# A change to a kernel

A Trainium2 kernel in raw Bass. Each change is traced through the code before it is run; then its result is given, and at the end why.

## The inputs

From the reference program:

~~~python
D_MODEL = 1024
BATCH = 1
SEQ = 512
DEPTH = 1
MEM_LEN = 256
HEAD_DIM = 64
CONV_CH = D_MODEL // 4
ATTN_HEADS = (3 * D_MODEL // 4) // HEAD_DIM
ATTN_WIDTH = ATTN_HEADS * HEAD_DIM
MIX_WIDTH = CONV_CH + ATTN_WIDTH
IN_WIDTH = 2 * CONV_CH + 3 * ATTN_WIDTH
CONV_KERNEL = 31
DILATED_BRANCHES = ((128, 1), (512, 4), (2048, 16))
ROPE_THETA = 10000.0
MEM_HEADS = 4
MEM_HEAD_DIM = D_MODEL // MEM_HEADS
N_GROUPS = 4
EXPERTS_PER_GROUP = 8
N_EXPERTS = N_GROUPS * EXPERTS_PER_GROUP
TOP_K = 2
EXPERT_FF = D_MODEL // 2
DISPATCH_BLOCK = 256
NORM_EPS = 1e-6
LN_EPS = 1e-5
N_HEADS_ATTN = 8
D_ATTN = N_HEADS_ATTN * HEAD_DIM
Q_BLOCK = 128
D_SSM = D_MODEL // 2
SSM_GROUP = 16
N_SSM_GROUPS = D_SSM // SSM_GROUP
SSM_STATE = 64
DT_MIN = 1e-3
DT_MAX = 1e-1
N_EXPERT_GROUPS = 4
N_EXPERTS_2 = N_EXPERT_GROUPS * EXPERTS_PER_GROUP
D_EXPERT = D_MODEL // 4
D_IN_PROJ = 3 * D_ATTN + N_HEADS_ATTN + D_SSM + 2 * D_MODEL
EPS = 1e-6
NEG_INF = -1e30
_drawn_inputs = setup_inputs
def setup_inputs(seed=0):
    out = dict(first_inputs(seed))
    for name, value in second_inputs(seed + 1).items():
        if name != "x":
            out[name + "_2"] = value
    return out
def setup_inputs(seed=0):
    import zlib
    import numpy as np
    out = dict(_drawn_inputs(seed))
    spreads = {}
    factors = {'xattn_norm_g': 4.065,
     'mem_norm_g': 3.891,
     'b_router': 5.224,
     'norm_mix_g_2': 3.472,
     'q_norm_g_2': 8.0,
     'k_norm_g_2': 6.496,
     'ssm_A_re_2': 64.0,
     'ssm_B_re_2': 3.155,
     'ssm_B_im_2': 3.254,
     'b_router_group_2': 28.421,
     'b_router_expert_2': 17.942,
     'b_group': 3.398,
     'norm_ffn_g_2': 5.241}
    for name, (base, spread) in spreads.items():
        noise = np.random.default_rng([zlib.crc32(name.encode()), seed]).standard_normal(out[name].shape)
        drawn = base * np.exp(spread * noise) if base else spread * noise
        out[name] = __import__('jax').numpy.asarray(drawn.astype(out[name].dtype))
    for name, factor in factors.items():
        out[name] = (out[name] * factor).astype(out[name].dtype)
    return out
~~~

## The kernel

This version passes the check below. Parts that the changes do not touch are left out, as marked.

~~~python
import math
from contextlib import ExitStack
import numpy as np
import concourse.bass as bass
from concourse import mybir
P = 128
F32 = mybir.dt.float32
I32 = mybir.dt.int32
ACT = mybir.ActivationFunctionType
ALU = mybir.AluOpType
AX = mybir.AxisListType.X
D = 1024
SEQ = 512
T = SEQ // P
KD = D // P
# ... lines 16 to 23 left out
NE = 32
NG = 4
EG = NE // NG
SLOT = 64
NOV = 16
NPAIR = NE // 2 + NOV // 2
FF1 = 512
FF2 = 256
# ... lines 32 to 38 left out
EXPERT_RING = 6
WORK = 12288
# ... lines 41 to 70 left out
def shared_semaphores():
    shared = {}
# ... lines 73 to 81 left out
    for tag, n in (("a1", HEADS * T), ("n5", 0), ("x5", MEM_HEADS * T), ("n6", 0), ("n7", 0), ("f2", 8 * T), ("n9", 0)):
        if not n:
            for what, family, m in (("added", "masked", T if tag == "n7" else 2 * T), ("xa", "probs", T),
                                    ("hd", "pT", T), ("ha", "out", 1 if tag == "n7" else T)):
                shared[f"{tag}_{what}"] = (f"attn_{family}", counts.get(family, 0))
                counts[family] = counts.get(family, 0) + m
            continue
        for what in ("scores", "masked", "probs", "turned", "pT", "rden", "pv", "out"):
            if tag == "x5" and what in ("masked", "rden"):
                continue
            shared[f"{tag}_{what}"] = (f"attn_{what}", counts.get(what, 0))
            counts[what] = counts.get(what, 0) + (KD if tag == "x5" and what in ("pv", "out") else n)
    for family, tags in (("sum", (("g1", 24), ("m4", 12), ("r3", 8), ("q5", 8), ("r5", 8), ("u", 4), ("glu", 4),
                                  ("fox", 12), ("mx", 32), ("r8", 8))),
                         ("out", (("g1", 24), ("m4", 12), ("fox", 12)))):
        base = 0
        for tag, n in tags:
            shared[f"{tag}_{family}"] = (f"dense_{family}", base)
            base += n
    for what, n in (("gexp", 2), ("gshift", 1), ("hmid", 16 * T), ("logits", T), ("onehot", T), ("ranks", T + 1),
                    ("slots", 3), ("table", 2), ("xinit", 16 * T), ("egate", 1), ("gtab", 1), ("gslot", 1)):
        shared[f"{what}9"] = (f"{what}6", n)
    shared["wr9_in"] = ("wr6_in", 16)
    for g in range(NG):
        shared[f"yadd9_{g}"] = (f"yadd6_{g}", 16 * EG)
    for what, family, first, n in (("lt", "sp_exp", 3, T), ("lsum", "k_done", 4, T), ("rowtok", "sp_ang", 1, 1),
                                   ("planned", "sp_tab", 1, 1)):
        shared[f"{what}6"] = (family, first)
        shared[f"{what}9"] = (family, first + n)
    for what, n in (("up", NE), ("silu", NE), ("hready", NE), ("hturned", NE), ("hTready", NE), ("ysum", NE),
                    ("yready", NE), ("xturned", NE // 2), ("xready", NE // 2)):
# ... lines 113 to 120 stand in the diff
    return shared
SHARED = shared_semaphores()
def recycled_semaphores():
    names = [f"over6_{what}" for what in ("turned", "xready", "up_0", "up_1", "upsum", "silu", "hready", "hturned",
# ... lines 125 to 134 stand in the diff
RECYCLED = recycled_semaphores()
def build(nc, a, out):
    es = ExitStack()
    with es:
        def sb(name, shape, dt=F32):
            return es.enter_context(nc.sbuf_tensor(name, shape, dt))
        sems = {}
        def S(name):
            name = RECYCLED.get(name, name)
            name = SHARED.get(name, (name, 0))[0]
            if name not in sems:
                sems[name] = es.enter_context(nc.semaphore(name))
            return sems[name]
        def since(name):
            return SHARED.get(name, (name, 0))[1]
# ... lines 150 to 158 stand in the diff
        ident = sb("ident", [P, P])
        junk = sb("junk", [P, D])
        junk2 = spare[:, 0:D]
        st = sb("st", [P, 64])
        halves = sb("halves", [P, 16])
# ... lines 164 to 167 left out
        class Area:
            def __init__(self, start=0):
                self.at = start
            def take(self, *shape):
                n = int(np.prod(shape))
                v = work[:, self.at:self.at + n]
                self.at += n
                assert self.at <= WORK, self.at
                if len(shape) == 2:
                    v = v.rearrange("p (a b) -> p a b", a=shape[0])
                if len(shape) == 3:
                    v = v.rearrange("p (a b c) -> p a b c", a=shape[0], b=shape[1])
# ... lines 180 to 220 left out
        place = {}
# ... lines 222 to 262 left out
        def norm_act(tag, src, width, tiles, dst, gain, at=0, eps=EPS):
            for t in range(tiles):
                nc.scalar.activation(junk[:, 0:width], src(t), ACT.Square,
                                     accum_out=st[:, at + t:at + t + 1]).then_inc(S(tag + "_sumsq"), 1)
# ... lines 267 to 272 left out
        def norm_dve(tag, src, width, tiles, mid, dst, gain, at=0, eps=EPS):
# ... lines 274 to 286 left out
        def norm_pool(tag, tiles, at=0):
# ... lines 288 to 338 left out
        def stage1_pe(pe):
# ... lines 340 to 342 left out
            for g in range(16 + 2):
                if g < 16:
# ... lines 345 to 351 left out
                    wv = weight(f"in{f // 4}")
# ... lines 353 to 388 left out
        def stage1_act(act):
            act.wait_ge(S("x_in"), 16)
# ... lines 391 to 432 left out
        def stage1_dve(dve):
# ... lines 434 to 436 left out
            dve.sem_inc(S("halves_set"), 1)
# ... lines 438 to 441 left out
            dve.wait_ge(S("x_in"), 16)
# ... lines 443 to 517 left out
        def stage1_pool(pool):
            pool.wait_ge(S("halves_set"), 1)
# ... lines 520 to 651 left out
        def mem_act(act):
            act.wait_ge(S("mem_in"), 16)
# ... lines 654 to 665 left out
        def mem_dve(dve):
            dve.wait_ge(S("mem_in"), 16)
# ... lines 668 to 697 left out
        def s5_scalars_act(act):
            nc.scalar.activation(sc[:, 0, :], col("log_dt", 0, SS), ACT.Exp).then_inc(S("sp_exp"), 1)
            act.wait_ge(S("sp_ra"), 1)
# ... lines 701 to 703 left out
            nc.scalar.activation(sc[:, 5:7, :], sc[:, 5:7, :], ACT.Sin).then_inc(S("sp_sin"), 1)
            act.wait_ge(S("sp_tab"), 1)
            nc.scalar.activation(tab_cs, tab_cs, ACT.Sin).then_inc(S("tab_sin"), 1)
        def s5_scalars_dve(dve):
# ... lines 708 to 713 left out
            dve.sem_inc(S("sp_ra"), 1)
# ... lines 715 to 746 left out
            dve.wait_ge(S("sp_sin"), 1)
# ... lines 748 to 778 left out
        def s5_matrices_pool(pool):
# ... lines 780 to 788 left out
            pool.dma_start(raw_bc, a["ssm_bc"]).then_inc(S("bc_in"), 16)
# ... lines 790 to 796 left out
            pool.wait_ge(S("bc_in"), 16)
# ... lines 798 to 860 left out
            for q in range(4):
                if q:
                    pool.wait_ge(S("k_done"), q)
                for c in range(2):
                    pool.dma_start(Hq[:, :, c, :], by_quad(Hm)[:, q, :, 288 * c:288 * c + 256]).then_inc(S("hq_in"), 16)
# ... lines 866 to 869 left out
        def s5_turn_pe(pe, n):
# ... lines 871 to 876 left out
            if n % 4 == 3:
                q = n // 4
                pe.wait_ge(S("hq_in"), 32 * (q + 1))
# ... lines 880 to 887 left out
        def s5_turned_act(act, n):
# ... lines 889 to 892 left out
            nc.scalar.copy(junk[:, PAIR * (n % 2):PAIR * (n % 2) + PAIR], ps[:, 6, :]).then_inc(S("gt_out"), 1)
            act.wait_ge(S("gt_out"), n + 1)
            act.dma_start(Gm[:, PAIR * i:PAIR * i + PAIR], junk[:, PAIR * (n % 2):PAIR * (n % 2) + PAIR]).then_inc(
# ... lines 896 to 903 left out
        def xattn_pe(pe):
# ... lines 905 to 915 left out
            for i in range(NX + 2):
# ... lines 917 to 934 left out
                if 0 <= j < NX:
                    pe.wait_ge(S("x5_norm"), j + 1)
# ... lines 937 to 942 left out
        def xattn_act(act):
# ... lines 944 to 948 left out
            for i in range(NX + 2):
                if i < NX:
                    act.wait_ge(S("x5_max"), i + 1)
# ... lines 952 to 957 left out
                if i >= 2 and (i - 2) % T == T - 1:
                    h = (i - 2) // T
                    for e in range(2):
                        act.wait_ge(S("x5_pv"), since("x5_pv") + 2 * h + e + 1)
                        nc.scalar.copy(hT[:, 2 * h + e, :], ps[:, 4 + e, :]).then_inc(S("x5_out"), 1)
# ... lines 963 to 965 left out
        def xattn_dve(dve):
            end_stage("dve", dve)
            for i in range(NX + 2):
# ... lines 969 to 976 left out
                if i < NX:
                    dve.wait_ge(S("x5_scores"), since("x5_scores") + i + 1)
                    dve.tensor_reduce(nmax[:, i:i + 1], ps[:, i % 2, 0:MEM], AX, ALU.min).then_inc(S("x5_max"), 1)
                    dve.wait_ge(S("x5_probs"), since("x5_probs") + i + 1)
                    link("dve", dve, dve.reciprocal(rden[:, 16 + i:17 + i], den[:, i:i + 1]))
                    dve.tensor_scalar(pr(i)[:, 0:MEM], pr(i)[:, 0:MEM], rden[:, 16 + i:17 + i], None,
                                      ALU.mult).then_inc(S("x5_norm"), 1)
# ... lines 984 to 1003 left out
        RT = work[:, 9728:WORK]
# ... lines 1005 to 1095 left out
        def resnorm_act(r, n, gain, m=None):
# ... lines 1097 to 1112 left out
            for t in range(T):
# ... lines 1114 to 1119 left out
                if m:
                    act.wait_ge(S(f"{n}_xn"), since(f"{n}_xn") + t + 1)
                    act.wait_ge(S(f"{n}_xa"), since(f"{n}_xa") + t + 1)
                    act.dma_start(hmid[t * P:t * P + P, :], xn[:, t, :]).then_inc(S(f"hmid{m}"), 16)
                    if t < 3:
                        act.dma_start(acc(m)[t * P:t * P + P, :], x[:, t, :]).then_inc(S(f"xinit{m}"), 16)
# ... lines 1126 to 1128 left out
            if m:
# ... lines 1130 to 1133 left out
                act.dma_start(acc(m)[3 * P:SEQ, :], x[:, 3, :]).then_inc(S(f"xinit{m}"), 16)
# ... lines 1135 to 1222 left out
        def slots_dve(m):
# ... lines 1224 to 1228 left out
            L(dve.tensor_tensor(tok_of[:, :, :, :].rearrange("p t c e -> p t (c e)"),
                                E12[:, :, :, :].rearrange("p t c e -> p t (c e)"),
                                tokid[:, :].unsqueeze(2).to_broadcast([P, T, 2 * NE]), ALU.mult))
# ... lines 1232 to 1238 stand in the diff
                        S(f"dve_chain"), 1)
                    chain_n["dve"] += 1
                dve.wait_ge(S("dve_chain"), chain_n["dve"])
                L(dve.tensor_reduce(rk[:, t0:t1, :], late[:, t0:t1, :, :], AX, ALU.add))
                dve.tensor_tensor(A64[:, t0:t1, :, :].rearrange("p t c s -> p (t c) s"),
                                  st[:, 40 + 2 * t0:40 + 2 * t1].unsqueeze(2).to_broadcast([P, 2 * n, SLOT]),
                                  row("iota_slot")[:, 0:SLOT].unsqueeze(1).to_broadcast([P, 2 * n, SLOT]),
# ... lines 1246 to 1253 left out
        def gates_pe(m):
            pe = nc.tensor
            pe.wait_ge(S(f"egate{m}"), since(f"egate{m}") + 1)
            for t in range(T):
                for c in range(2):
                    for h in range(2):
# ... lines 1260 to 1283 stand in the diff
                link("dve", dve, i)
            sh = lambda n: [P, 8, n]
            if piece == 0:
# ... lines 1287 to 1293 left out
                L(dve.tensor_copy(late_rank[:, 0:3, :], ps[:, 7, 0:3 * NE].rearrange("p (t e) -> p t e", t=3)))
                L(dve.tensor_copy(late_rank[:, 3, :], ps[:, 4, 0:NE]))
                L(dve.tensor_copy(cnt[:, 0, :], ps[:, 5, 0:NE]))
# ... lines 1297 to 1304 left out
                dve.tensor_tensor(egate, E12[:, :, :, :].rearrange("p t c e -> p (t c) e"),
                                  gates[:, :].unsqueeze(2).to_broadcast(sh(NE)), ALU.mult).then_inc(S(f"egate{m}"), 1)
            elif piece == 1:
                L(dve.memset(cnt[:, 4, :], 1.0))
                L(dve.memset(rowtok[:, NPAIR:NPAIR + 1], SEQ))
                L(dve.memset(rowdst[:, NE + NOV:NE + NOV + 1], 2 * SEQ))
                steps = [P, NE, SEQ // SLOT - 1]
                L(dve.tensor_tensor(over, cnt[:, 0, :].unsqueeze(2).to_broadcast(steps),
                                    row("over_step").unsqueeze(1).to_broadcast(steps), ALU.is_gt))
                L(dve.tensor_reduce(cnt[:, 1, :].unsqueeze(2), over, AX, ALU.add))
                L(dve.tensor_tensor_scan(cnt[:, 2, :], cnt[:, 4, :], cnt[:, 1, :], 0.0, ALU.mult, ALU.add))
                L(dve.tensor_tensor(cnt[:, 3, :], cnt[:, 2, :], cnt[:, 1, :], ALU.subtract))
                L(dve.scalar_tensor_tensor(cnt[:, 3, :], cnt[:, 3, :], float(SLOT), row("over_row"), ALU.mult, ALU.add))
            elif piece == 2:
                full = [P, T, NE]
                L(dve.scalar_tensor_tensor(te, late_rank, float(SLOT), cnt[:, 3, :].unsqueeze(1).to_broadcast(full),
# ... lines 1321 to 1327 stand in the diff
                L(dve.tensor_scalar(dests[:, :, 2], dests[:, :, 0], -float(NE * SLOT), None, ALU.add))
                L(dve.tensor_tensor(Gb, dests[:, :, 2:3].to_broadcast(sh(NOV + 1)),
                                    row("iota_block").unsqueeze(1).to_broadcast(sh(NOV + 1)), ALU.is_ge))
                L(dve.tensor_tensor(Bb, Gb[:, :, 0:NOV], Gb[:, :, 1:NOV + 1], ALU.subtract))
                L(dve.tensor_reduce(dests[:, :, 1:2], Gb[:, :, 1:NOV + 1], AX, ALU.add))
                L(dve.scalar_tensor_tensor(dests[:, :, 3], dests[:, :, 1], -float(SLOT), dests[:, :, 2], ALU.mult, ALU.add))
            elif piece == 3:
                L(dve.tensor_tensor(Ab, dests[:, :, 3:4].to_broadcast(sh(SLOT)),
                                    row("iota_slot")[:, 0:SLOT].unsqueeze(1).to_broadcast(sh(SLOT)), ALU.is_equal))
                for t in range(T):
                    L(dve.tensor_scalar(Rb[:, 2 * t:2 * t + 2, 0:NOV], Bb[:, 2 * t:2 * t + 2, :], tokid[:, t:t + 1], None,
                                        ALU.mult))
                L(dve.tensor_tensor(Rb[:, :, NOV:2 * NOV], Bb, gates[:, :].unsqueeze(2).to_broadcast(sh(NOV)), ALU.mult))
                dve.sem_inc(S(f"slots{m}"), 1)
                bshape = [1, NOV, NE]
                L(dve.tensor_tensor(be_f[0:1, :, :], row("iota_over")[0:1, :].unsqueeze(2).to_broadcast(bshape),
                                    cnt[0:1, 2, :].unsqueeze(1).to_broadcast(bshape), ALU.is_ge))
                L(dve.tensor_reduce(Gb[0:1, 1, 0:NOV].unsqueeze(2), be_f[0:1, :, :], AX, ALU.add))
                L(dve.tensor_scalar(Gb[0:1, 1, 0:NOV], Gb[0:1, 1, 0:NOV], float(NE - 1), None, ALU.min))
                L(dve.tensor_copy(blk_e[0:1, 0:NOV], Gb[0:1, 1, 0:NOV]))
                L(dve.tensor_scalar(cnt[0:1, 5, 0:1], cnt[0:1, 2, NE - 1:NE], 0.5, 0.25, ALU.mult, ALU.add))
                L(dve.tensor_scalar(cnt[0:1, 5, 0:1], cnt[0:1, 5, 0:1], ROUND, None, ALU.add))
                L(dve.tensor_scalar(n_blk[0:1, 0:1], cnt[0:1, 5, 0:1], -ROUND, None, ALU.add))
            else:
                dve.wait_ge(S(f"table{m}"), since(f"table{m}") + 2)
                tab = ps[:, 5, 448:480]
                for h in range(2):
                    r = slice(64 * h, 64 * h + 64)
                    L(dve.tensor_scalar(rowtok[r, NE // 2:NPAIR], tab[r, 0:NOV].rearrange("p (j h) -> p h j", h=2)[:, h, :],
                                        float(SEQ), None, ALU.add))
                L(dve.tensor_scalar(rowdst[:, NE:NE + NOV], tab[:, 0:NOV], 2.0, col("row_half"), ALU.mult, ALU.add))
                L(dve.tensor_copy(gslot[:, NE:NE + NOV], tab[:, NOV:2 * NOV]))
                dve.sem_inc(S(f"planned{m}"), 1)
        def late_pe(m):
            pe = nc.tensor
            pe.wait_ge(S(f"slots{m}"), since(f"slots{m}") + 3)
            for c in range(8):
                for h in range(2):
                    last = nc.tensor.matmul(ps[64 * h:64 * h + 64, 5, 448:480], Ab[:, c, :], Rb[:, c, :], start=c == 0,
                                            stop=c == 7)
            last.then_inc(S(f"table{m}"), 1)
        def moe_route_pool(pool, m, w):
            after_stage(pool, STAGES_TO_MOE1 if m == 6 else STAGES_TO_MOE2)
            pool.dma_start(RT[:, 0:512], w).then_inc(S(f"wr{m}_in"), 16)
            resnorm_pool(f"n{m}")
        xg = work[:, 0:4 * D].rearrange("p (a n) -> p a n", a=4)
        xTb = work[:, 4 * D:6 * D].rearrange("p (a k s) -> p a k s", a=2, k=KD)
        yb = work[:, 6 * D:8 * D].rearrange("p (a n) -> p a n", a=4)
        gb = work[:, 8 * D:8 * D + 512].rearrange("p (a n) -> p a n", a=2)
        hb = work[:, 8 * D + 512:9 * D].rearrange("p (a n) -> p a n", a=2)
        hTb = work[:, 9 * D:9 * D + 512].rearrange("p (a c s) -> p a c s", a=2, c=2)
        turned_x = ps[:, 2:4, :].rearrange("p a (b s) -> p (a b) s", s=P)
        def expert(o):
            return o % NG * EG + o // NG
# ... lines 1382 to 1395 stand in the diff
        def turn_tile(src):
            for k in range(KD):
                last = nc.tensor.transpose(ps[:, 2 + k // 4, (k % 4) * P:(k % 4) * P + P], src[:, k * P:k * P + P],
                                           ident[:, :])
            return last
        def up_matmuls(bank, xT, up, ff):
            hw = ff // 2
            for k in range(KD):
                for hf in range(2):
                    last = nc.tensor.matmul(ps[64 * hf:64 * hf + 64, bank, 0:ff].rearrange("p (w n) -> p w n", w=2),
                                            xT[:, k, :], up[:, :, k * ff + hf * hw:k * ff + hf * hw + hw],
# ... lines 1407 to 1412 left out
        def down_matmuls(bank, hT_, down, ff):
            nch = ff // 2 // P
            for i in range(2 * nch):
                for hf in range(2):
                    last = nc.tensor.matmul(ps[64 * hf:64 * hf + 64, bank, :],
                                            hT_[:, i % nch, 64 * (i // nch):64 * (i // nch) + 64],
                                            down[:, i, hf * 512:hf * 512 + 512],
# ... lines 1420 to 1426 stand in the diff
                if j:
                    n("xready", j)
                turn_tile(xg[:, j % 4, :]).then_inc(S(f"xturned{m}"), 1)
            pe.sem_inc(S(f"over{m}_upsum"), 2)
            pe.sem_inc(S(f"over{m}_ysum"), 2)
            turn(0)
            for i in range(NE + lag):
                if i == 8:
                    late_pe(m)
                if i < NE:
                    g = 2 * (i % places)
                    pe.wait_ge(S(f"w{m}_{g}"), since(f"w{m}_{g}") + 32 * (i // places + 1))
                    n("xready", i // 2 + 1)
                    if i >= 2:
                        n("hready", i - 1)
                    up_matmuls(i % 2, xTb[:, i // 2 % 2, :, 64 * (i % 2):64 * (i % 2) + 64],
                               expert_views(ff, places, i)[0], ff).then_inc(S(f"up{m}"), 1)
                    if i == 0:
                        gates_pe(m)
                    if i % 2 == 0 and i // 2 + 1 < NE // 2:
                        turn(i // 2 + 1)
                j = i - 1
                if 0 <= j < NE:
                    n("hready", j + 1)
                    if j >= 2:
                        n("hTready", j - 1)
                    turn_h(4 + j % 2, hb[:, j % 2, 0:ff // 2], ff).then_inc(S(f"hturned{m}"), 1)
                j = i - lag
                if j >= 0:
                    g = 2 * (j % places) + 1
                    pe.wait_ge(S(f"w{m}_{g}"), since(f"w{m}_{g}") + 16 * (j // places + 1))
                    n("hTready", j + 1)
                    if j >= 2:
                        n("yready", j - 1)
                    if j == 1:
                        n("gslot", 1)
# ... lines 1463 to 1469 stand in the diff
                if i < NE:
                    n("up", i + 1)
                    if i >= 2:
                        n("hready", i - 1)
                    nc.scalar.activation(gb[:, i % 2, 0:hw], ps[:, i % 2, 0:hw], ACT.Silu).then_inc(S(f"silu{m}"), 1)
                if i == 0:
                    n("gtab", 1)
                    nc.scalar.copy(gslot[:, 0:NE], ps[:, 7, 0:NE]).then_inc(S(f"gslot{m}"), 1)
                    n("gslot", 1)
                j = i - lag
                if j >= 0:
                    n("ysum", j + 1)
                    if j >= 4:
                        act.wait_ge(S(f"yadd{m}_{j % 4}"), since(f"yadd{m}_{j % 4}") + 16 * (j // 4))
                    nc.scalar.activation(yb[:, j % 4, :], ps[:, 6 + j % 2, :], ACT.Identity,
                                         scale=gslot[:, expert(j):expert(j) + 1]).then_inc(S(f"yready{m}"), 1)
                    n("yready", j + 1)
                    e = j + places
                    if e < NE:
                        down = expert_views(ff, places, e)[1].rearrange("p (h c) n -> p h (c n)", h=2)
                        act.dma_start(down, w_down[0, expert(e)].rearrange("(h i c) n -> i h (c n)", h=2, c=hw // P)).then_inc(
                            S(f"w{m}_{2 * (e % places) + 1}"), 16)
        def moe_dve(dve, m, ff, gain, places):
            hw = ff // 2
            n = lambda what, v: dve.wait_ge(S(f"{what}{m}"), since(f"{what}{m}") + v)
            g0 = COLS[gain][0]
            def take_x(j):
                n("xturned", j + 1)
                if j >= 2:
                    n("up", 2 * j - 2)
                dve.tensor_tensor(xTb[:, j % 2, :, :], turned_x,
                                  cols[:, g0:g0 + KD].unsqueeze(2).to_broadcast([P, KD, P]), ALU.mult
                                  ).then_inc(S(f"xready{m}"), 1)
            late_dve(m, 0)
            take_x(0)
            for i in range(NE + 1):
                if i in (2, 3, 4):
                    late_dve(m, i - 1)
                if i < NE:
                    n("silu", i + 1)
                    if i >= 2:
                        n("hturned", i - 1)
                    dve.tensor_tensor(hb[:, i % 2, 0:hw], gb[:, i % 2, 0:hw], ps[:, i % 2, hw:ff], ALU.mult).then_inc(
                        S(f"hready{m}"), 1)
                    if i % 2 == 0 and i // 2 + 1 < NE // 2:
                        take_x(i // 2 + 1)
                j = i - 1
                if j >= 0:
                    n("hturned", j + 1)
                    if j == 9:
                        late_dve(m, 4)
                    if j >= 2:
                        n("ysum", j - 1)
                    dve.tensor_copy(hTb[:, j % 2, 0:hw // P, :],
                                    ps[:, 4 + j % 2, 0:hw].rearrange("p (c s) -> p c s", s=P)).then_inc(
                        S(f"hTready{m}"), 1)
        def moe_pool(pool, m):
            pool.wait_ge(S(f"rowtok{m}"), since(f"rowtok{m}") + 1)
            pool.wait_ge(S(f"hmid{m}"), since(f"hmid{m}") + 16 * T)
            def gather(j):
                if j >= 4:
                    pool.wait_ge(S(f"xturned{m}"), since(f"xturned{m}") + j - 3)
                pool.indirect_dma_start(out=xg[:, j % 4, :], out_offset=None, in_=hmid,
                                        in_offset=bass.IndirectOffsetOnAxis(ap=rowtok[:, j:j + 1], axis=0),
                                        bounds_check=SEQ - 1, oob_is_err=False).then_inc(S(f"xg{m}_{j % 4}"), 16)
            for j in range(4):
                gather(j)
            pool.wait_ge(S(f"xinit{m}"), since(f"xinit{m}") + 16 * T)
            for e in range(NE):
# ... lines 1539 to 1544 left out
                if e == NE - 4:
# ... lines 1546 to 1548 left out
                    add_rows(pool, m, rowdst[:, NE + NOV:NE + NOV + 1], yb[:, 0, :]).then_inc(S(f"over{m}_store"), 16)
# ... lines 1550 to 1556 left out
        def over_gather(pool, m, tokens):
            pool.indirect_dma_start(out=xg[:, 0, :], out_offset=None, in_=hmid,
                                    in_offset=bass.IndirectOffsetOnAxis(ap=tokens, axis=0),
                                    bounds_check=SEQ - 1, oob_is_err=False).then_inc(S(f"over{m}_x"), 16)
        def moe_sp(sp, m, wa, wb, wc, ff, places):
            nch = ff // 2 // P
            def load_up(e):
                up = expert_views(ff, places, e)[0]
                for w, dst in ((wa, up[:, 0, :]), (wb, up[:, 1, :])):
                    sp.dma_start(dst, w[0, expert(e)].rearrange("(p k) n -> p (k n)", p=P)).then_inc(
                        S(f"w{m}_{2 * (e % places)}"), 16)
            def load_down(e):
# ... lines 1569 to 1575 stand in the diff
                load_up(1)
                sp.wait_ge(S("w_used0"), since("w_used0") + 15)
                load_down(0)
                sp.wait_ge(S("w_used0"), since("w_used0") + 16)
                load_down(1)
            else:
                sp.wait_ge(S("w_used1"), since("w_used1") + 19)
                for e in range(2):
                    load_up(e)
                    load_down(e)
                sp.wait_ge(S("w_used1"), since("w_used1") + 21)
# ... lines 1587 to 1592 stand in the diff
        def over_pe(pe, m, ff, places):
            pe.wait_ge(S(f"planned{m}"), since(f"planned{m}") + 1)
            pairs = pe.value_load(n_blk[0:1, 0:1], min_val=0, max_val=NOV // 2)
            n = lambda what, v: pe.wait_ge(S(f"{what}{m}"), since(f"{what}{m}") + v)
            with pe.Fori(0, NOV // 2) as i:
                with pe.If(i < pairs):
                    n("xready", NE // 2)
                    pe.wait_ge(S(f"over{m}_x"), i * 16 + 16)
                    turn_tile(xg[:, 0, :]).then_inc(S(f"over{m}_turned"), 1)
                    for p in range(2):
                        b = i * 2 + p
                        n("hready", NE - 1 + p)
                        pe.wait_ge(S(f"over{m}_xready"), i + 1)
                        pe.wait_ge(S(f"over{m}_up_{p}"), i * 32 + 32)
                        up_matmuls(p, xTb[:, 0, :, 64 * p:64 * p + 64], expert_views(ff, places, NE - places + p)[0],
                                   ff).then_inc(S(f"over{m}_upsum"), 1)
                    for p in range(2):
                        b = i * 2 + p
                        n("hTready", NE - 1 + p)
                        pe.wait_ge(S(f"over{m}_hready"), b + 1)
                        turn_h(4 + p, hb[:, p, 0:ff // 2], ff).then_inc(S(f"over{m}_hturned"), 1)
                        n("yready", NE - 1 + p)
                        pe.wait_ge(S(f"over{m}_hTready"), b + 1)
                        pe.wait_ge(S(f"over{m}_down_{p}"), i * 16 + 16)
                        pe.wait_ge(S(f"over{m}_yready"), b + 1)
                        down_matmuls(6 + p, hTb[:, p, :, :], expert_views(ff, places, NE - places + p)[1],
                                     ff).then_inc(S(f"over{m}_ysum"), 1)
            end_stage("pe", pe)
# ... lines 1621 to 1706 left out
        def over_sp(sp, m, wa, wb, wc, ff, places):
            nch = ff // 2 // P
            sp.wait_ge(S(f"planned{m}"), since(f"planned{m}") + 1)
            pairs = sp.value_load(n_blk[0:1, 0:1], min_val=0, max_val=NOV // 2)
            n = lambda what, v: sp.wait_ge(S(f"{what}{m}"), since(f"{what}{m}") + v)
            with sp.Fori(0, NOV // 2) as i:
                with sp.If(i < pairs):
                    for p in range(2):
                        b = i * 2 + p
                        up, down = expert_views(ff, places, NE - places + p)
                        e = sp.value_load(blk_e[0:1, bass.ds(b, 1)], min_val=0, max_val=NE - 1)
                        n("up", NE - places + p + 1)
                        sp.wait_ge(S(f"over{m}_upsum"), b + 1)
                        for w, dst in ((wa, up[:, 0, :]), (wb, up[:, 1, :])):
                            sp.dma_start(dst, w[0, bass.ds(e, 1)].rearrange("o (p k) n -> p (o k n)", p=P)).then_inc(
                                S(f"over{m}_up_{p}"), 16)
                        n("ysum", NE - places + p + 1)
                        sp.wait_ge(S(f"over{m}_ysum"), b + 1)
                        sp.dma_start(down.rearrange("p (h c) n -> p h (c n)", h=2),
                                     wc[0, bass.ds(e, 1)].rearrange("o (h i c) n -> i (o h) (c n)", h=2, c=nch)
                                     ).then_inc(S(f"over{m}_down_{p}"), 16)
# ... lines 1728 to 1756 left out
        def entry_act(act):
# ... lines 1758 to 1762 left out
            def scale(t):
                act.wait_ge(S("n7_rstd"), since("n7_rstd") + t + 1)
                nc.scalar.activation(xn[:, t, 512:D], x[:, t, 512:D], ACT.Identity, scale=qn(t)).then_inc(S("n7_xa"), 1)
# ... lines 1766 to 1779 left out
        def entry_dve(dve):
            def L(i):
                link("dve", dve, i)
            def gained(t):
                dve.wait_ge(S(f"xback_{t}"), 16)
                dve.tensor_tensor(x[:, t, :], xn[:, t, :], final_g, ALU.mult).then_inc(S("n7_added"), 1)
            def variances(t):
                w1, w2 = st[:, 8 + 2 * t:9 + 2 * t], st[:, 9 + 2 * t:10 + 2 * t]
# ... lines 1788 to 1791 left out
                dve.tensor_scalar(w2, st[:, 4 + t:5 + t], 1.0 / D, st[:, 16 + t:17 + t], ALU.mult, ALU.add).then_inc(
                    S("n7_var"), 1)
            def scale(t):
                dve.wait_ge(S("n7_rstd"), since("n7_rstd") + t + 1)
                dve.tensor_scalar(xn[:, t, 0:512], x[:, t, 0:512], qn(t), None, ALU.mult).then_inc(S("n7_xn"), 1)
# ... lines 1797 to 1820 left out
        def s5_pe(pe):
# ... lines 1822 to 1834 left out
            accumulate(ps[0:H2, 4, :], [(wfv[:, k, :], hT[:, k, :]) for k in range(KD)]).then_inc(S("f_sum"), 1)
# ... lines 1836 to 1879 left out
        def s5_act(act):
# ... lines 1881 to 1888 left out
            for hf in range(2):
# ... lines 1890 to 1895 left out
                for b in range(2):
                    act.wait_ge(S("yt_sum"), 2 * hf + b + 1)
                    nc.scalar.copy(ysT[:, 2 * hf:2 * hf + 2, :].rearrange("p h (c t) -> p t h c", t=STEPS)[:, 4 * b:4 * b + 4],
                                   ps[:, 2 * hf + b, :].rearrange("p (t h c) -> p t h c", t=4, h=2)).then_inc(S("ysT_out"), 1)
# ... lines 1900 to 1906 left out
        def s5_dve(dve):
# ... lines 1908 to 1910 left out
            dve.memset(Xs[:, :, :, 0:1], 0.0).then_inc(S("x_zero"), 1)
# ... lines 1912 to 1915 left out
            dve.wait_ge(S("x_zero"), 1)
# ... lines 1917 to 1980 left out
        def glu_dve(dve):
            def L(i):
                link("dve", dve, i)
            for hf in range(2):
                y, t_ = of_half(ysT, hf), of_half(gl_t, hf)
                dve.wait_ge(S("ysT_out"), 2 * hf + 2)
# ... lines 1987 to 1993 left out
            for f in range(NU):
                dve.wait_ge(S("glu_sig"), f + 1)
                dve.tensor_tensor(ysT[:, f, :], gl_a[:, f, :], gl_t[:, f, :], ALU.mult).then_inc(S("glu_done"), 1)
# ... lines 1997 to 2008 left out
        def fox_in_pe(pe):
# ... lines 2010 to 2018 left out
            def turn(part):
                pe.wait_ge(S("fox_qn"), 4 * (part + 1))
# ... lines 2021 to 2051 left out
        def fox_in_act(act):
# ... lines 2053 to 2057 left out
            for g in range(12):
                act.wait_ge(S("fox_sum"), since("fox_sum") + g + 1)
                if g < 8:
                    if g >= 2:
                        act.wait_ge(S("fox_ss"), g - 1)
                    nc.scalar.activation(junk[:, (g % 2) * 512:(g % 2) * 512 + 512], ps[:, g, :], ACT.Square).then_inc(
                        S("fox_sq"), 1)
                    nc.scalar.copy(qk[:, g, :], ps[:, g, :]).then_inc(S("fox_out"), 1)
                else:
                    if g == 8:
                        act.wait_ge(S("glu_done"), NU)
# ... lines 2069 to 2075 left out
                if g in (8, 9):
                    for i in (4 * (g - 8), 4 * (g - 8) + 2):
                        act.wait_ge(S("fox_turned"), i + 1)
                        fox_place(act, i).then_inc(S("fox_placed_act"), 1)
# ... lines 2080 to 2086 left out
        def fox_in_dve(dve):
            def L(i):
                link("dve", dve, i)
            def normed(part):
                dve.wait_ge(S("fox_rstd"), part + 1)
                dve.wait_ge(S("fox_out"), since("fox_out") + 4 * (part + 1))
                for g in range(4 * part, 4 * part + 4):
                    v = qk[:, g, :].rearrange("p (h d) -> p h d", d=64)
                    dve.tensor_tensor(v, v, qstat[:, 128 + g * 8:136 + g * 8].unsqueeze(2).to_broadcast([P, 8, 64]),
                                      ALU.mult).then_inc(S("fox_qn"), 1)
# ... lines 2097 to 2121 left out
            for i in range(1, 8, 2):
                dve.wait_ge(S("fox_turned"), i + 1)
                fox_place(dve, i).then_inc(S("fox_placed_dve"), 1)
# ... lines 2125 to 2180 left out
        def fox_dve(dve):
# ... lines 2182 to 2200 left out
            for f in range(1, 4, 2):
                dve.wait_ge(S("f2_oturned"), f + 1)
                dve.tensor_copy(oT[:, f, :], ps[:, 4 + f, :]).then_inc(S("oT_dve"), 1)
# ... lines 2204 to 2219 left out
        def oT_act(act):
            for f in range(0, 4, 2):
                act.wait_ge(S("f2_oturned"), f + 1)
                nc.scalar.copy(oT[:, f, :], ps[:, 4 + f, :]).then_inc(S("oT_act"), 1)
        mixT = wk_(2048, KD, SEQ)
        sg = wk_(6144, 8, SEQ)
        def mix2_pe(pe):
            for c in range(2):
                for b, (nm, src, kt) in enumerate((("ga", hT, KD), ("gs", hT, KD), ("pa", oT, 4), ("ps", ysT, 4))):
                    if c == 0 and b == 1:
                        turn_o2(pe)
                    if c == 0 and b == 2:
                        pe.wait_ge(S("oT_act"), 2)
                        pe.wait_ge(S("oT_dve"), 2)
                        pe.wait_ge(S("glu_done"), NU)
# ... lines 2235 to 2281 left out
        def _(sp):
            sp.dma_start(x[:, :, :], a["x"][0].rearrange("(t p) n -> p t n", p=P)).then_inc(S("x_in"), 16)
            for dst, src in ((cols[:, :], a["cols"]), (rows[:, :], a["rows"].to_broadcast([P, NROW])),
                             (ident[:, :], a["ident"]), (mask1[:, :], a["mask1"]),
                             (tri[:, :], a["tri"]), (tokid[:, :], a["tokid"]),
# ... lines 2287 to 2296 stand in the diff
            for b in range(2):
                sp.wait_ge(S(f"g_out{b}"), 16 * SS // 2)
# ... lines 2299 to 2306 stand in the diff
            stage1_pe(pe)
            attn1_pe(pe)
            mem_pe(pe)
            mix_pe(pe)
            resnorm_pe("r3", "n5", lambda k: hT[:, k, :], ["w_out0", "w_out1"], 0)
# ... lines 2312 to 2319 stand in the diff
            entry_pe(pe)
            s5_pe(pe)
            glu_pe(pe)
            fox_in_pe(pe)
            fox_pe(pe)
# ... lines 2325 to 2332 stand in the diff
            act.dma_start(memx, a["mem"][0].rearrange("(t p) n -> p t n", p=P)).then_inc(S("mem_in"), 16)
            attn1_act(act)
            mem_act(act)
            norm_act("nm", o1, AW, T, lambda k: hT[:, k, :], mix_gain)
            end_stage("act", act)
# ... lines 2338 to 2344 stand in the diff
            glu_act(act)
            fox_in_act(act)
# ... lines 2347 to 2353 stand in the diff
            stage1_dve(dve)
            attn1_dve(dve)
            mem_dve(dve)
            norm_dve("nm", o1, AW, T, o1, lambda k: hT[:, k, :], mix_gain)
            end_stage("dve", dve)
            resnorm_dve("r3", "n5", "xattn_g")
# ... lines 2360 to 2366 stand in the diff
            glu_dve(dve)
            fox_in_dve(dve)
            fox_dve(dve)
# ... lines 2370 to 2376 stand in the diff
            pool.dma_start(wfv, a["w_in_2"][0][:, 1536:1544].rearrange("(k p) n -> p k n", p=P)).then_inc(S("wf_in"), 16)
            stage1_pool(pool)
            s5_matrices_pool(pool)
# ... lines 2380 to 2388 left out
def columns(v, n):
    return np.asarray(v, np.float32).reshape(n, P).T
def host_arrays(i):
    f = lambda n: np.asarray(i[n])
    cols = np.zeros((P, NCOL), np.float32)
# ... lines 2394 to 2398 left out
    put("moe_g", f("moe_norm_g")[0].reshape(P, KD))
# ... lines 2400 to 2404 left out
    put("ffn2_g", f("norm_ffn_g_2")[0].reshape(P, KD))
# ... lines 2406 to 2471 left out
~~~

## The check

Each version is built for the chip and then run in the instruction-level simulator with its race detector on. The run must end, and the outputs must be finite and agree with the reference within bounds. A version can fail by a data race, a semaphore race, a deadlock, NaN or inf, wrong values, a read of memory that it has not written, or a refusal by the build. The simulator fills memory that was never written with NaN and refuses most reads of bytes that still belong to an earlier tile. The race detector takes semaphore waits and drains, with what follows from them, as order. Queue order serves between TensorE's matmuls and transposes, except in the row-tile case below; on another engine it does not order a compute instruction's write after an earlier compute instruction's read, whatever the distance. It also counts as data races, when nothing orders them, two engines on one PSUM bank and 32-partition quadrant, reads included; two matmuls from different row tiles of one tiling mode into one bank and quadrant; and two Pool instructions in which different Q7 cores both read or both write the same 16 partitions, the cores being counted from each operand's start partition. A wait on an engine's compute instruction covers its earlier compute instructions. Most reads of SBUF or PSUM bytes last written under another tensor's name are refused, padding included.

## Change 1, to the kernel above

~~~diff
--- before.py
+++ after.py
@@ -113,8 +113,8 @@
         shared[f"{what}9"] = (f"{what}6", n)
     for q in range(4):
         shared[f"xg9_{q}"] = (f"xg6_{q}", 16 * NE // 2 // 4)
-    for i in range(4):
-        shared[f"w9_{i}"] = (f"w6_{i}", (16 if i % 2 else 32) * NE // 2)
+    for i in range(6):
+        shared[f"w9_{i}"] = (f"w6_{i}", (16 if i % 2 else 32) * len(range(i // 2, NE, 3)))
     for slot in range(RING):
         shared[f"w_landed1_{slot}"] = (f"w_landed0_{slot}", 16 * 16 // RING)
     shared["w_used1"] = ("w_used0", 16)
@@ -125,10 +125,10 @@
                                           "hTready", "down_0", "down_1", "ysum", "yready", "tokcol", "added")]
     taken = {name.replace("over6", "over9"): name for name in names}
     later = ("u_out", "f_out", "u_turned", "ut_act", "ut_dve", "v_sum", "s5_rot", "x_ready", "y_sum", "yst_out", "yt_sum",
-             "x_zero", "ysT_out", "glu_done", "fox_qn", "fox_placed_act", "fox_placed_dve", "oT_act", "oT_dve")
+             "x_zero", "ysT_out", "glu_done", "fox_qn", "fox_placed_act", "fox_placed_dve", "oT_act", "oT_dve", "w9_6", "w9_7", "w9_8", "w9_9", "w9_10", "w9_11")
     earlier = ("raw_ready", "rot_c_ready", "swapped", "swap_used", "rotated", "conv_tap", "conv_turned", "conv_done",
                "ctok_in", "ln_done", "ln_sig", "angles", "ln_var", "ln_rstd", "sines", "perm_in", "zeros", "zeroed",
-               "halves_set")
+               "halves_set", "x_in", "mem_in", "bc_in", "hq_in", "x5_max", "x5_norm")
     assert len(later) == len(earlier)
     taken.update(zip(later, earlier))
     return taken
@@ -150,9 +150,10 @@
         ps = es.enter_context(nc.psum_tensor("ps", [P, 8, 512], F32))
         ring = sb("ring", [P, EXPERT_RING, KD * 512])
         spare = ring[:, RING:EXPERT_RING, :].rearrange("p a n -> p (a n)")
-        x = sb("x", [P, T, D])
-        hT = sb("hT", [P, KD, SEQ])
-        xn = sb("xn", [P, T, D])
+        kept = sb("kept", [P, 3 * T * D])
+        x = kept[:, 0:T * D].rearrange("p (t n) -> p t n", t=T)
+        hT = kept[:, T * D:2 * T * D].rearrange("p (k n) -> p k n", k=KD)
+        xn = kept[:, 2 * T * D:3 * T * D].rearrange("p (t n) -> p t n", t=T)
         work = sb("work", [P, WORK])
         cols = sb("cols", [P, NCOL])
         rows = sb("rows", [P, NROW])
@@ -1232,7 +1233,7 @@
             for t0, t1 in ((0, 3), (3, 4)):
                 n = t1 - t0
                 dve.wait_ge(S(f"ranks{m}"), since(f"ranks{m}") + t1)
-                late = hl(0, T, 2, NE)
+                late = hl(junk, 0, T, 2, NE)
                 rank = (ps[:, 7, 0:3 * NE] if t0 == 0 else ps[:, 4, 0:NE]).rearrange("p (t e) -> p t e", t=n)
                 for c in range(2):
                     dve.tensor_tensor(late[:, t0:t1, c, :], E12[:, t0:t1, c, :], rank, ALU.mult).then_inc(
@@ -1260,24 +1261,24 @@
                         last = nc.tensor.matmul(ps[64 * h:64 * h + 64, 7, 0:NE], A64[:, t, c, :], egate[:, 2 * t + c, :],
                                                 start=t == 0 and c == 0, stop=t == 3 and c == 1)
             last.then_inc(S(f"gtab{m}"), 1)
-        def hl(at, *shape):
-            v = hT[:, 2:KD, :].rearrange("p k n -> p (k n)")[:, at:at + int(np.prod(shape))]
+        def hl(base, at, *shape):
+            v = base[:, at:at + int(np.prod(shape))]
             if len(shape) == 2:
                 v = v.rearrange("p (a b) -> p a b", a=shape[0])
             if len(shape) == 3:
                 v = v.rearrange("p (a b c) -> p a b c", a=shape[0], b=shape[1])
             return v
-        late_rank = hl(256, T, NE)
-        egate = hl(384, 8, NE)
-        cnt = hl(640, 8, NE)
-        over = hl(896, NE, SEQ // SLOT - 1)
-        dests = hl(1120, 8, 4)
-        Gb = hl(1152, 8, NOV + 1)
-        Bb = hl(1288, 8, NOV)
-        Rb = hl(1416, 8, 2 * NOV)
-        Ab = hl(1672, 8, SLOT)
-        be_f = hl(2200, NOV, NE)
-        te = hl(2712, T, NE)
+        late_rank = hl(RT, 0, T, NE)
+        egate = hl(RT, 128, 8, NE)
+        cnt = hl(RT, 384, 8, NE)
+        Bb = hl(RT, 640, 8, NOV)
+        over = hl(RT, 1024, NE, SEQ // SLOT - 1)
+        Gb = hl(RT, 1248, 8, NOV + 1)
+        Rb = hl(RT, 1408, 8, 2 * NOV)
+        te = hl(RT, 1664, T, NE)
+        dests = hl(RT, 1792, 8, 4)
+        Ab = hl(junk, 0, 8, SLOT)
+        be_f = hl(junk, 512, NOV, NE)
         def late_dve(m, piece):
             dve = nc.vector
             def L(i):
@@ -1321,7 +1322,7 @@
                                            ALU.is_ge, ALU.mult))
                 L(dve.tensor_tensor(te, te, late_rank, ALU.add))
                 L(dve.tensor_tensor(te, te, row("first_row").unsqueeze(1).to_broadcast(full), ALU.add))
-                pick = hl(0, T, 2, NE)
+                pick = hl(junk, 0, T, 2, NE)
                 L(dve.tensor_tensor(pick, E12[:, :, :, :], te.unsqueeze(2).to_broadcast([P, T, 2, NE]), ALU.mult))
                 dv = dests[:, :, 0].rearrange("p (t c) -> p t c", c=2)
                 L(dve.tensor_reduce(dv, pick, AX, ALU.add))
@@ -1382,14 +1383,20 @@
         def step(eng):
             eng.sem_inc(S("steps"), 1)
         def expert_views(ff, places, e):
-            if places == 2:
-                up, down = (ring[:, 0:2, :], ring[:, 2, :]) if e % 2 == 0 else (ring[:, 4:6, :], ring[:, 3, :])
+            place = e % places
+            if places == 3 and place < 2:
+                up, down = (ring[:, 4:6, :], ring[:, 3, :]) if place else (ring[:, 0:2, :], ring[:, 2, :])
             else:
-                size = EXPERT_RING * KD * 512 // places
-                at = (e + 2) % places * size
-                wv = ring[:, :, :].rearrange("p a n -> p (a n)")[:, at:at + size]
-                up = wv[:, 0:2 * KD * ff].rearrange("p (w n) -> p w n", w=2)
-                down = wv[:, 2 * KD * ff:size]
+                size = 3 * KD * ff
+                in_ring = places * 2 // 3
+                if place < in_ring:
+                    at = (place + 2) % in_ring * size
+                    wv = ring[:, :, :].rearrange("p a n -> p (a n)")[:, at:at + size]
+                    up, down = wv[:, 0:2 * KD * ff], wv[:, 2 * KD * ff:size]
+                else:
+                    at = (place - in_ring) * size
+                    up, down = kept[:, at + size - 2 * KD * ff:at + size], kept[:, at:at + size - 2 * KD * ff]
+                up = up.rearrange("p (w n) -> p w n", w=2)
             return up, down.rearrange("p (c n) -> p c n", n=D)
         def by_chunk(v, ff):
             return v.rearrange("p (i c) -> p c i", c=ff // 2 // P)
@@ -1420,7 +1427,7 @@
                                             start=i == 0, stop=i == 2 * nch - 1)
             return last
         def moe_pe(pe, m, ff, places):
-            lag = 1 if places == 2 else 2
+            lag = 1 if ff == FF1 else 2
             n = lambda what, v: pe.wait_ge(S(f"{what}{m}"), since(f"{what}{m}") + v)
             def turn(j):
                 pe.wait_ge(S(f"xg{m}_{j % 4}"), since(f"xg{m}_{j % 4}") + 16 * (j // 4 + 1))
@@ -1463,7 +1470,7 @@
                     down_matmuls(6 + j % 2, hTb[:, j % 2, :, :], expert_views(ff, places, j)[1], ff).then_inc(
                         S(f"ysum{m}"), 1)
         def moe_act(act, m, ff, places, w_down):
-            lag = 1 if places == 2 else 2
+            lag = 1 if ff == FF1 else 2
             hw = ff // 2
             n = lambda what, v: act.wait_ge(S(f"{what}{m}"), since(f"{what}{m}") + v)
             for i in range(NE + lag):
@@ -1569,7 +1576,7 @@
                 down = expert_views(ff, places, e)[1].rearrange("p (h c) n -> p h (c n)", h=2)
                 sp.dma_start(down, wc[0, expert(e)].rearrange("(h i c) n -> i h (c n)", h=2, c=nch)).then_inc(
                     S(f"w{m}_{2 * (e % places) + 1}"), 16)
-            if places == 2:
+            if places == 3:
                 sp.wait_ge(S("w_used0"), since("w_used0") + 14)
                 load_up(0)
                 sp.wait_ge(S("x5_pv"), since("x5_pv") + KD)
@@ -1587,6 +1594,12 @@
                 for e in range(2, 4):
                     load_up(e)
                     load_down(e)
+            sp.wait_ge(S(f"xg{m}_0"), since(f"xg{m}_0") + 16)
+            for e in range(places * 2 // 3, places):
+                load_up(e)
+                if e == places * 2 // 3:
+                    sp.wait_ge(S(f"xinit{m}"), since(f"xinit{m}") + 16 * T)
+                load_down(e)
             for e in range(places, NE):
                 sp.wait_ge(S(f"up{m}"), since(f"up{m}") + e - places + 1)
                 load_up(e)
@@ -2287,10 +2300,10 @@
                              (posi[:, :], a["positions"].unsqueeze(0).to_broadcast([P, SEQ]))):
                 sp.dma_start(dst, src).then_inc(S("par_in"), 16)
             load_part(sp, False)
-            moe_sp(sp, 6, a["w1"], a["w3"], a["w2"], FF1, 2)
+            moe_sp(sp, 6, a["w1"], a["w3"], a["w2"], FF1, 3)
             sp.wait_ge(S("planned6"), since("planned6") + 1)
             sp.dma_start(final_g, a["final_norm_g"].unsqueeze(0).to_broadcast([P, D])).then_inc(S("fg_in"), 16)
-            over_sp(sp, 6, a["w1"], a["w3"], a["w2"], FF1, 2)
+            over_sp(sp, 6, a["w1"], a["w3"], a["w2"], FF1, 3)
             sp.wait_ge(S("pool_over"), 1)
             for t in range(T):
                 sp.dma_start(xn[:, t, :], hres[t * P:t * P + P, :]).then_inc(S(f"xback_{t}"), 16)
@@ -2299,8 +2312,8 @@
                 sp.wait_ge(S(f"h_out{b}"), 16 * SS // 4)
             sp.wait_ge(S("t_out"), 16 * STEPS)
             load_part(sp, True)
-            moe_sp(sp, 9, a["w_expert_gate_2"], a["w_expert_up_2"], a["w_expert_down_2"], FF2, 4)
-            over_sp(sp, 9, a["w_expert_gate_2"], a["w_expert_up_2"], a["w_expert_down_2"], FF2, 4)
+            moe_sp(sp, 9, a["w_expert_gate_2"], a["w_expert_up_2"], a["w_expert_down_2"], FF2, 6)
+            over_sp(sp, 9, a["w_expert_gate_2"], a["w_expert_up_2"], a["w_expert_down_2"], FF2, 6)
         @block.tensor
         def _(pe):
             pe.wait_ge(S("par_in"), 16 * 7)
@@ -2312,8 +2325,8 @@
             xattn_pe(pe)
             resnorm_pe("r5", "n6", lambda k: hT[:, k, :], ["w_xo0", "w_xo1"], 0, 6)
             ranks_pe(6)
-            moe_pe(pe, 6, FF1, 2)
-            over_pe(pe, 6, FF1, 2)
+            moe_pe(pe, 6, FF1, 3)
+            over_pe(pe, 6, FF1, 3)
             pe.wait_ge(S("pool_over"), 1)
             for name in sorted(RECYCLED.values()):
                 pe.sem_clear(S(name))
@@ -2325,8 +2338,8 @@
             mix2_pe(pe)
             resnorm_pe("r8", "n9", lambda k: mixT[:, k, :], ["w_out_20", "w_out_21"], 1, 9)
             ranks_pe(9)
-            moe_pe(pe, 9, FF2, 4)
-            over_pe(pe, 9, FF2, 4)
+            moe_pe(pe, 9, FF2, 6)
+            over_pe(pe, 9, FF2, 6)
         @block.scalar
         def _(act):
             stage1_act(act)
@@ -2338,7 +2351,7 @@
             resnorm_act("r3", "n5", "xattn_g")
             xattn_act(act)
             resnorm_act("r5", "n6", "moe_g", 6)
-            moe_act(act, 6, FF1, 2, a["w2"])
+            moe_act(act, 6, FF1, 3, a["w2"])
             over_act(act, 6, FF1)
             entry_act(act)
             s5_act(act)
@@ -2347,7 +2360,7 @@
             fox_act(act)
             mix2_act(act)
             resnorm_act("r8", "n9", "ffn2_g", 9)
-            moe_act(act, 9, FF2, 4, a["w_expert_down_2"])
+            moe_act(act, 9, FF2, 6, a["w_expert_down_2"])
             over_act(act, 9, FF2)
         @block.vector
         def _(dve):
@@ -2360,7 +2373,7 @@
             xattn_dve(dve)
             resnorm_dve("r5", "n6", "moe_g", 6)
             slots_dve(6)
-            moe_dve(dve, 6, FF1, "moe_g", 2)
+            moe_dve(dve, 6, FF1, "moe_g", 3)
             over_dve(dve, 6, FF1, "moe_g")
             entry_dve(dve)
             s5_dve(dve)
@@ -2370,7 +2383,7 @@
             mix2_dve(dve)
             resnorm_dve("r8", "n9", "ffn2_g", 9)
             slots_dve(9)
-            moe_dve(dve, 9, FF2, "ffn2_g", 4)
+            moe_dve(dve, 9, FF2, "ffn2_g", 6)
             over_dve(dve, 9, FF2, "ffn2_g")
         @block.gpsimd
         def _(pool):
~~~

### Trace

1. Hunks in order.
- `shared_semaphores`: `w9_0..5` based on `w6_0..5`, with base 32 or 16 times `len(range(i // 2, NE, 3))`.
- `recycled_semaphores`: `w9_6..11` take over `x_in, mem_in, bc_in, hq_in, x5_max, x5_norm`.
- `x`, `hT`, `xn` become slices of one tensor `kept` (12288 columns).
- `late` and `pick` move to `junk`.
- `late_rank` to `dests` move from `hT` to `RT`; `Ab` and `be_f` move to `junk`.
- `expert_views`: 3 places (FF1) or 6 (FF2), the last third in `kept`.
- `lag` keyed on `ff`.
- `moe_sp`: branch test, plus a block loading the `kept` places after waits on `xg` and `xinit`.
- Call sites: 2 becomes 3, 4 becomes 6.

2. Semaphore bases. For m=6, place 0 holds experts 0,3,...,30 (11), place 1 holds 1,...,31 (11), place 2 holds 2,...,29 (10). `w6_0` ends at 32·11=352, `w6_4` at 320, `w6_5` at 160. The bases give `len(range(0,32,3))`=11, `len(range(1,32,3))`=11, `len(range(2,32,3))`=10. These agree. In `moe_pe` the wait `32 * (i // places + 1)` for i=0, 17, 29 is 32, 192 (place 2, sixth use) and 320, each matching the number of loads into that place.

3. Recycled names. `later` was 19 and gains 6; `earlier` was 19 and gains 6, so the assert holds at 25. Are the clears ordered after waits on, say, `x_in`? The clears come after `pe.wait_ge(S("pool_over"), 1)`; waits on `x_in` are in stage 1 of ACT and DVE, on `bc_in` in the Pool matrices stage, on `hq_in` in PE itself, on `x5_max` in ACT xattn code and on `x5_norm` in PE xattn code. All precede the MoE in program order on their engines. The new increments of `w9_6..11` come from SP in `moe_sp(sp, 9, ...)`, after the h/t waits and `load_part(sp, True)`, and later from ACT. The chain from the clear to SP partly runs through unprinted lines, but nothing printed breaks it.

4. `kept` sizes. x is columns 0:4096, hT 4096:8192, xn 8192:12288. The total equals the three former tensors, so space does not grow. `x[:, t, :]` is columns 1024t to 1024t+1024.

5. Late planning buffers. In `RT` (2560 wide): late_rank 0:128, egate 128:384, cnt 384:640, Bb 640:768, over 1024:1248, Gb 1248:1384, Rb 1408:1664, te 1664:1792, dests 1792:1824. These do not overlap each other. The router weights `RT[:, 0:512]` are read before ranks exist. The gap 768:1024 and the part above 1824 leave room for `E12` and `A64`, whose lines are left out. `junk`: late 0:256 is reduced before `pick`; `pick` is used in piece 2, `Ab` 0:512 and `be_f` 512:1024 are written in piece 3 on the same chained DVE. `Ab` is read by `late_pe` at i=8, and `junk` is not touched in the printed `moe_act`. Could the ACT Square of tile 3 still be writing `junk` when `late` starts? `slots_dve` follows `resnorm_dve`, which needs the later rstd values; its text is left out. Nothing printed contradicts the order.

6. `expert_views` for m=6: `places == 3`, place 0 and 1 are the old ring views. Place 2: size 3·8·512=12288, `in_ring`=2, `at`=0. `up` = kept[4096:12288], that is hT and xn; `down` = kept[0:4096], that is x. Width 8192 rearranges to two rows of 4096, matching `w[0, expert(e)]` at 8·512 columns per partition.

7. m=6 block in `moe_sp`: wait `xg6_0` ≥ 16, `load_up(2)`, then wait `xinit6` ≥ 64, then `load_down(2)`. Is xn still being read when `load_up(2)` starts? `gather(0)` is issued after `pool.wait_ge(S(f"hmid{m}"), ... 16 * T)`, and the hmid DMAs are the readers of xn; the transposes behind the ranks come before `rowtok`. hT's planning buffers have left it. x is overwritten only after all four `xinit` transfers. The line `sp.wait_ge(S(f"xinit{m}"), since(f"xinit{m}") + 16 * T)` closes the x question for m=6.

8. m=9 in the same block: places=6, `in_ring`=4, size 3·8·256=6144. Place 4: `at`=0, `up` = kept[6144−4096 : 6144] = kept[2048:6144], `down` = kept[0:2048]. Place 5: `at`=6144, `up` = kept[8192:12288], `down` = kept[6144:8192]. So `up` of expert 4 starts inside x: columns 2048:4096 are `x[:, 2, :]` and `x[:, 3, :]`, and `up[:, 0, :]` (2048 wide) is exactly those two tiles.

9. Who still reads them? `resnorm_act` for m=9 issues `act.dma_start(acc(m)[t * P:t * P + P, :], x[:, t, :])` for t<3 and `act.dma_start(acc(m)[3 * P:SEQ, :], x[:, 3, :])` last, each adding 16 to `xinit9`. In the block the order is: `sp.wait_ge(S(f"xg{m}_0"), ... + 16)`, then `load_up(4)`, then the `xinit` wait. The upload of expert 4 therefore has only the `xg` wait before it.

10. Does the `xg` wait imply `xinit`? `moe_pool` waits `rowtok` and `hmid`, issues `gather(0..3)`, and only afterwards does `pool.wait_ge(S(f"xinit{m}"), ...)`. Gather 0 thus carries the hmid completions but not the xinit ones. The tile 3 transfer is issued on the ACT queue after the tile 3 hmid transfer, so completion of hmid says nothing of it. The Trainium skill's DMA page says that nothing orders DMAs across the 16 engines and that the completion semaphore is the ordering an author has. The write is on the SP queue, the read on the ACT queue. `rowtok` derives from ranks, not from these transfers. Earlier SP waits for m=9, `w_used1` ≥ 19 and 21, concern weight slots, and the 19-to-21 range fits the r8 projections, before or beside the xinit transfers; no xinit increment feeds them. Lines 1130 to 1133 are left out, but they come before the issue of the tile 3 transfer and cannot supply its completion to SP.

11. So in m=9 the DMA write of kept[2048:4096] and the DMA reads of x tiles 2 and 3 are unordered. In time the read may finish first, so the values may be right; the detector still sees no order.

12. Remaining places. Expert 5 comes after the `xinit` wait: its views lie in hT and xn; the DMA reads of xn are covered as in step 7 by hmid, and the logits matmuls' reads of hT come, behind the ranks, before `rowtok`. The overflow loop uses experts 29, 30 for m=6 (places 2 and 0), with `n("up", NE - places + p + 1)` = 30 and 31, which cover the last readers; for m=9 experts 26, 27 are ring places 2, 3. `xn` is refilled for the entry stage after `pool_over`. `lag` stays 1 for FF1 and 2 for FF2. SP's new waits depend on Pool and ACT work that does not need expert 2 or 4, so there is no cycle.

13. Weighing: the semaphore counts, views and buffer moves close on the printed lines, with some `RT` tenants unseen. The m=6 reuse is ordered, while m=9 places `load_up(4)` across x tiles 2 and 3 ahead of the wait that would release them. The forecast is a data race between the expert 4 weight load and the `xinit9` transfers.

Verdict before the run: it fails with a data race (chance of passing: 13 in 100).

### Result

The version failed with a data race.

~~~text
RaceCondition: Single-core race (core 0)
WRITE(kept) without proper synchronization with prior op READ(kept) that updates xinit6 to 128, but this WRITE only waited on xinit6 >= 112. Both are SDMA packets (numbered per (queue, engine) ring, over the whole run, in the order their producers registered them): prior is packets on HWDGE queue of Activation (qActDynamicHW) engines 0,1,2,3,4,5,6,7,8,9,10,11,12,13,14,15 (#72 on engine 0); current is packets on HWDGE queue of SP (qSPDynamicHW) engines 0,1,2,3,4,5,6,7,8,9,10,11,12,13,14,15 (#136 on engine 0): different DMA queues, and nothing but a waited semaphore orders packets across queues. [cut]
Prior Instruction I-7802 : ACT DMACopy out=[dt.float32@out_set+393216:[[1024, 128], [1, 1024]]] in=[dt.float32@kept_set+3072:[[12288, 128], [1, 1024]]] queue=qActDynamicHW mode=Copy oob_is_err=True cce_op=AluOpType.bypass single_packet=False ant_dge_precooked=True  update:S[xinit6]+=16
Current Instruction I-337 :  SP DMACopy wait:S[xg6_0]>=80 out=[dt.float32@kept_set+2048:[[12288, 128], [1, 2048]]] in=[dt.float32@in_w_expert_gate_2_set+262144:[[2048, 128], [1, 2048]]] queue=qSPDynamicHW mode=Copy oob_is_err=True cce_op=AluOpType.bypass single_packet=False ant_dge_precooked=True  update:S[bc_in]+=16
~~~

## Why change 1 failed

Another version passed the same check. Against the failing version:

~~~diff
--- before.py
+++ after.py
@@ -128,7 +128,7 @@
              "x_zero", "ysT_out", "glu_done", "fox_qn", "fox_placed_act", "fox_placed_dve", "oT_act", "oT_dve", "w9_6", "w9_7", "w9_8", "w9_9", "w9_10", "w9_11")
     earlier = ("raw_ready", "rot_c_ready", "swapped", "swap_used", "rotated", "conv_tap", "conv_turned", "conv_done",
                "ctok_in", "ln_done", "ln_sig", "angles", "ln_var", "ln_rstd", "sines", "perm_in", "zeros", "zeroed",
-               "halves_set", "x_in", "mem_in", "bc_in", "hq_in", "x5_max", "x5_norm")
+               "halves_set", "x_in", "mem_in", "sp_ra", "sp_sin", "x5_max", "x5_norm")
     assert len(later) == len(earlier)
     taken.update(zip(later, earlier))
     return taken
@@ -1394,7 +1394,7 @@
                     wv = ring[:, :, :].rearrange("p a n -> p (a n)")[:, at:at + size]
                     up, down = wv[:, 0:2 * KD * ff], wv[:, 2 * KD * ff:size]
                 else:
-                    at = (place - in_ring) * size
+                    at = (places - 1 - place) * size
                     up, down = kept[:, at + size - 2 * KD * ff:at + size], kept[:, at:at + size - 2 * KD * ff]
                 up = up.rearrange("p (w n) -> p w n", w=2)
             return up, down.rearrange("p (c n) -> p c n", n=D)
@@ -1597,9 +1597,11 @@
             sp.wait_ge(S(f"xg{m}_0"), since(f"xg{m}_0") + 16)
             for e in range(places * 2 // 3, places):
                 load_up(e)
-                if e == places * 2 // 3:
+                if places == 3:
                     sp.wait_ge(S(f"xinit{m}"), since(f"xinit{m}") + 16 * T)
                 load_down(e)
+                if e == 4:
+                    sp.wait_ge(S(f"xinit{m}"), since(f"xinit{m}") + 16 * T)
             for e in range(places, NE):
                 sp.wait_ge(S(f"up{m}"), since(f"up{m}") + e - places + 1)
                 load_up(e)
~~~

For m=9 there are 6 places of size 3·8·256 = 6144, and place 4 gets `at = (place - in_ring) * size` = 0. Its `up` is therefore kept[2048:6144], whose first half, kept[2048:4096], is tiles 2 and 3 of `x`. In the new block of `moe_sp`, `load_up(4)` follows only the `xg` wait (base 64, so 80). The `xinit` wait comes after it.

ACT copies `x[:, 3, :]` out with the last transfer that raises `xinit6`, to 64 + 64 = 128. I-7802 reads columns 3072 to 4096 on the ACT queue; I-337 writes 2048 to 4096 on the SP queue, knowing only 112 = 64 + 48. Nothing orders the pair.

The deciding rule comes from the message and the Trainium skill's DMA page alike: only a completed semaphore orders DMAs on different queues.

The repair's `at = (places - 1 - place) * size` sends place 4 to 6144, in `hT` and `xn`, and place 5 to 0. The wait after `if e == 4:` then stands before `load_up(5)`, the first load that now overwrites `x`. That is a cure for this race. The other hunk, which recycles `sp_ra` and `sp_sin` in place of `bc_in` and `hq_in`, does not order this pair, and why it is there is not shown. With 3 places the wait still precedes `load_down`, the load into `x`.

On a chip the hazard is real by the same page: weights could land in rows still being copied to the accumulator. Whether timing would expose it is not run.

The trace in hindsight. The forecast was right. Steps 8 to 10 decided it: expert 4's view over x tiles 2 and 3, loaded ahead of the `xinit` wait.

Step 10 is false in "carries the hmid completions but not the xinit ones": the message credits the write with `xinit6` >= 112, which is 64 + 48, three of the four transfers. Step 11 is false in "DMA reads of x tiles 2 and 3 are unordered": only tile 3's read, at 128, was. Which wait supplied the 112 the message does not say.

The message settles that the `xg` wait does not reach the last transfer.

Steps 3 and 5 rested partly on left-out lines. Step 11's guess that the values may be right was not run.

To carry over. When loads are added into a buffer that another queue's DMAs still read, work out the columns of every place for each configuration and check that the wait for the last of those reads precedes the first load that overlaps them.
